# Rebalancing the expert-table transposes and value-row copies between the per-head loop and the query phase

A Trainium2 kernel in raw Bass, reviewed for correctness before it was run.

## The reference

~~~python
import math
import jax, jax.numpy as jnp
from jax import lax
import numpy as np
D_MODEL = 2048
BATCH = 1
SEQ = 512
DEPTH = 1
DEC_BATCH = 1
DEC_SEQ = 32
PAST_LEN = 256
CHUNK = 64
EPS = 1e-6
D_CONV = D_MODEL // 2
CONV_WIDTH = 31
CONV_STATE = CONV_WIDTH - 1
N_HEADS = 8
D_HEAD = 64
D_VHEAD = 2 * D_HEAD
D_ATTN = N_HEADS * D_VHEAD
ROPE_THETA = 10000.0
Q_BLOCK = 128
NEG_INF = -1e30
PEER_HEADS = 8
PEER_NKEYS = 128
PEER_EXPERTS = PEER_NKEYS * PEER_NKEYS
PEER_DKEY = 128
PEER_TOPK = 16
PEER_BLOCK = 128
OFF_GLU_A = 0
OFF_GLU_B = OFF_GLU_A + D_CONV
OFF_Q = OFF_GLU_B + D_CONV
OFF_K = OFF_Q + N_HEADS * 2 * D_HEAD
OFF_V = OFF_K + N_HEADS * 2 * D_HEAD
OFF_GATE_C = OFF_V + D_ATTN
OFF_GATE_A = OFF_GATE_C + D_MODEL
D_IN_PROJ = OFF_GATE_A + D_MODEL
kernel_name = "hybrid_conformer_diffattn_peer_stream_step"
def lambda_init(layer):
    return 0.8 - 0.6 * math.exp(-0.3 * layer)
def rms_norm(x, g):
    xf = x.astype(jnp.float32)
    y = xf * lax.rsqrt(jnp.mean(xf * xf, axis=-1, keepdims=True) + EPS)
    return (y * g.astype(jnp.float32)).astype(x.dtype)
def layer_norm(x, g, b):
    xf = x.astype(jnp.float32)
    mu = jnp.mean(xf, axis=-1, keepdims=True)
    var = jnp.mean(jnp.square(xf - mu), axis=-1, keepdims=True)
    y = (xf - mu) * lax.rsqrt(var + EPS)
    return (y * g.astype(jnp.float32) + b.astype(jnp.float32)).astype(x.dtype)
def rope(x, pos):
    half = D_HEAD // 2
    inv = ROPE_THETA ** (-jnp.arange(half, dtype=jnp.float32) / half)
    ang = pos.astype(jnp.float32)[:, None] * inv[None, :]
    cos = jnp.cos(ang)[:, None, None, :]
    sin = jnp.sin(ang)[:, None, None, :]
    xf = x.astype(jnp.float32)
    x1, x2 = xf[..., :half], xf[..., half:]
    return jnp.concatenate([x1 * cos - x2 * sin, x2 * cos + x1 * sin], axis=-1).astype(x.dtype)
def diff_core(q, k, v, mask, lam):
    s = jnp.einsum('bqhcd,bkhcd->bhcqk', q, k).astype(jnp.float32) * (D_HEAD ** -0.5)
    if mask is not None:
        s = jnp.where(mask[None, None, None], s, NEG_INF)
    p = jax.nn.softmax(s, axis=-1)
    a = p[:, :, 0] - lam * p[:, :, 1]
    return jnp.einsum('bhqk,bkhe->bqhe', a.astype(v.dtype), v)
def attn_branch(z, pos, k_past, v_past, p, lam_init):
    B_, T_, _ = z.shape
    q = z[..., OFF_Q:OFF_K].reshape(B_, T_, N_HEADS, 2, D_HEAD)
    k = z[..., OFF_K:OFF_V].reshape(B_, T_, N_HEADS, 2, D_HEAD)
    v = z[..., OFF_V:OFF_GATE_C].reshape(B_, T_, N_HEADS, D_VHEAD)
    q = rope(rms_norm(q, p['q_norm_g']), pos)
    k = rope(rms_norm(k, p['k_norm_g']), pos)
    f32 = jnp.float32
    lam = (jnp.exp(jnp.sum(p['lambda_q1'].astype(f32) * p['lambda_k1'].astype(f32)))
           - jnp.exp(jnp.sum(p['lambda_q2'].astype(f32) * p['lambda_k2'].astype(f32)))
           + lam_init)
    if k_past is None:
        nb = T_ // Q_BLOCK
        qb = jnp.moveaxis(q.reshape(B_, nb, Q_BLOCK, N_HEADS, 2, D_HEAD), 1, 0)
        k_chunk = jnp.arange(T_) // CHUNK
        def blk(args):
            qi, i = args
            q_chunk = (i * Q_BLOCK + jnp.arange(Q_BLOCK)) // CHUNK
            mask = k_chunk[None, :] <= q_chunk[:, None]
            return diff_core(qi, k, v, mask, lam)
        o = lax.map(blk, (qb, jnp.arange(nb)))
        o = jnp.moveaxis(o, 0, 1).reshape(B_, T_, N_HEADS, D_VHEAD)
    else:
        k_all = jnp.concatenate([k_past, k], axis=1)
        v_all = jnp.concatenate([v_past, v], axis=1)
        o = diff_core(q, k_all, v_all, None, lam)
    o = rms_norm(o, p['subln_g']) * (1.0 - lam_init)
    return o.reshape(B_, T_, D_ATTN), k, v
def conv_branch(z, conv_hist, p):
    glu = z[..., OFF_GLU_A:OFF_GLU_B] * jax.nn.sigmoid(z[..., OFF_GLU_B:OFF_Q])
    u = jnp.concatenate([conv_hist.astype(glu.dtype), glu], axis=1)
    w = p['conv_dw_w'].reshape(CONV_WIDTH, 1, D_CONV).astype(u.dtype)
    c = lax.conv_general_dilated(u, w, window_strides=(1,), padding='VALID',
                                 dimension_numbers=('NWC', 'WIO', 'NWC'),
                                 feature_group_count=D_CONV)
    c = c + p['conv_dw_b']
    c = layer_norm(c, p['conv_ln_g'], p['conv_ln_b'])
    c = c * jax.nn.sigmoid(c)
    return c @ p['w_conv_out'], u[:, -CONV_STATE:]
def peer(h, w_pq, sub_k1, sub_k2, u_tab, v_tab):
    B_, T_, D = h.shape
    flat = h.reshape(-1, D)
    n = flat.shape[0]
    nblk = -(-n // PEER_BLOCK)
    flat = jnp.pad(flat, ((0, nblk * PEER_BLOCK - n), (0, 0)))
    f32 = jnp.float32
    half = PEER_DKEY // 2
    def blk(xb):
        q = (xb @ w_pq).reshape(PEER_BLOCK, PEER_HEADS, PEER_DKEY).astype(f32)
        s1 = jnp.einsum('thd,nd->thn', q[..., :half], sub_k1.astype(f32))
        s2 = jnp.einsum('thd,nd->thn', q[..., half:], sub_k2.astype(f32))
        v1, i1 = lax.top_k(s1, PEER_TOPK)
        v2, i2 = lax.top_k(s2, PEER_TOPK)
        cand = (v1[..., :, None] + v2[..., None, :]).reshape(PEER_BLOCK, PEER_HEADS, PEER_TOPK * PEER_TOPK)
        cidx = (i1[..., :, None] * PEER_NKEYS + i2[..., None, :]).reshape(PEER_BLOCK, PEER_HEADS, PEER_TOPK * PEER_TOPK)
        sc, j = lax.top_k(cand, PEER_TOPK)
        idx = jnp.take_along_axis(cidx, j, axis=-1)
        g = jax.nn.softmax(sc, axis=-1)
        ue = u_tab[idx]
        ve = v_tab[idx]
        a = jnp.einsum('td,thkd->thk', xb, ue).astype(f32)
        wgt = (g * jax.nn.gelu(a, approximate=False)).astype(xb.dtype)
        return jnp.einsum('thk,thkd->td', wgt, ve)
    out = lax.map(blk, flat.reshape(nblk, PEER_BLOCK, D))
    return out.reshape(-1, D)[:n].reshape(B_, T_, D)
def layer(x, pos, conv_hist, k_past, v_past, p, lam_init):
    h = rms_norm(x, p['norm1_g'])
    z = h @ p['w_in']
    conv_out, conv_state = conv_branch(z, conv_hist, p)
    attn_o, k_new, v_new = attn_branch(z, pos, k_past, v_past, p, lam_init)
    attn_out = attn_o @ p['w_attn_out']
    merged = (jax.nn.sigmoid(z[..., OFF_GATE_C:OFF_GATE_A]) * conv_out
              + jax.nn.sigmoid(z[..., OFF_GATE_A:D_IN_PROJ]) * attn_out)
    x = x + merged @ p['w_out']
    h2 = rms_norm(x, p['norm2_g'])
    x = x + peer(h2, p['peer_wq'], p['peer_k1'], p['peer_k2'], p['peer_u'], p['peer_v'])
    return x, k_new, v_new, conv_state
def setup_inputs(seed: int = 0) -> dict:
    key = jax.random.key(seed)
    ks = jax.random.split(key, 32)
    nrm = jax.random.normal
    f = jnp.float32
    L = DEPTH
    return {
        'x_prompt': nrm(ks[0], (BATCH, SEQ, D_MODEL), f),
        'x_sample': nrm(ks[1], (DEC_BATCH, DEC_SEQ, D_MODEL), f),
        'cache_attn_k': nrm(ks[2], (L, DEC_BATCH, PAST_LEN, N_HEADS, 2, D_HEAD), f),
        'cache_attn_v': nrm(ks[3], (L, DEC_BATCH, PAST_LEN, N_HEADS, D_VHEAD), f),
        'state_conv': nrm(ks[4], (L, DEC_BATCH, CONV_STATE, D_CONV), f) * 0.5,
        'norm1_g': 1.0 + 0.02 * nrm(ks[5], (L, D_MODEL), f),
        'w_in': nrm(ks[6], (L, D_MODEL, D_IN_PROJ), f) * D_MODEL ** -0.5,
        'conv_dw_w': nrm(ks[7], (L, CONV_WIDTH, D_CONV), f) * CONV_WIDTH ** -0.5,
        'conv_dw_b': 0.02 * nrm(ks[8], (L, D_CONV), f),
        'conv_ln_g': 1.0 + 0.02 * nrm(ks[9], (L, D_CONV), f),
        'conv_ln_b': 0.02 * nrm(ks[10], (L, D_CONV), f),
        'w_conv_out': nrm(ks[11], (L, D_CONV, D_MODEL), f) * D_CONV ** -0.5,
        'q_norm_g': 1.0 + 0.02 * nrm(ks[12], (L, D_HEAD), f),
        'k_norm_g': 1.0 + 0.02 * nrm(ks[13], (L, D_HEAD), f),
        'lambda_q1': 0.1 * nrm(ks[14], (L, D_HEAD), f),
        'lambda_k1': 0.1 * nrm(ks[15], (L, D_HEAD), f),
        'lambda_q2': 0.1 * nrm(ks[16], (L, D_HEAD), f),
        'lambda_k2': 0.1 * nrm(ks[17], (L, D_HEAD), f),
        'subln_g': 1.0 + 0.02 * nrm(ks[18], (L, D_VHEAD), f),
        'w_attn_out': nrm(ks[19], (L, D_ATTN, D_MODEL), f) * D_ATTN ** -0.5,
        'w_out': nrm(ks[20], (L, D_MODEL, D_MODEL), f) * D_MODEL ** -0.5,
        'norm2_g': 1.0 + 0.02 * nrm(ks[21], (L, D_MODEL), f),
        'peer_wq': nrm(ks[22], (L, D_MODEL, PEER_HEADS * PEER_DKEY), f) * D_MODEL ** -0.5,
        'peer_k1': nrm(ks[23], (L, PEER_NKEYS, PEER_DKEY // 2), f) * (PEER_DKEY // 2) ** -0.5,
        'peer_k2': nrm(ks[24], (L, PEER_NKEYS, PEER_DKEY // 2), f) * (PEER_DKEY // 2) ** -0.5,
        'peer_u': nrm(ks[25], (L, PEER_EXPERTS, D_MODEL), f) * D_MODEL ** -0.5,
        'peer_v': nrm(ks[26], (L, PEER_EXPERTS, D_MODEL), f) * 0.5,
    }
def reference(x_prompt, x_sample, cache_attn_k, cache_attn_v, state_conv,
              norm1_g, w_in, conv_dw_w, conv_dw_b, conv_ln_g, conv_ln_b, w_conv_out,
              q_norm_g, k_norm_g, lambda_q1, lambda_k1, lambda_q2, lambda_k2, subln_g,
              w_attn_out, w_out, norm2_g, peer_wq, peer_k1, peer_k2, peer_u, peer_v):
    pos_p = jnp.arange(x_prompt.shape[1])
    pos_s = x_sample.shape[1] * 0 + PAST_LEN + jnp.arange(x_sample.shape[1])
    xp, xs = x_prompt, x_sample
    kp_l, vp_l, cp_l, ksl, vsl, csl = [], [], [], [], [], []
    for l in range(DEPTH):
        p = dict(norm1_g=norm1_g[l], w_in=w_in[l], conv_dw_w=conv_dw_w[l], conv_dw_b=conv_dw_b[l],
                 conv_ln_g=conv_ln_g[l], conv_ln_b=conv_ln_b[l], w_conv_out=w_conv_out[l],
                 q_norm_g=q_norm_g[l], k_norm_g=k_norm_g[l], lambda_q1=lambda_q1[l],
                 lambda_k1=lambda_k1[l], lambda_q2=lambda_q2[l], lambda_k2=lambda_k2[l],
                 subln_g=subln_g[l], w_attn_out=w_attn_out[l], w_out=w_out[l], norm2_g=norm2_g[l],
                 peer_wq=peer_wq[l], peer_k1=peer_k1[l], peer_k2=peer_k2[l],
                 peer_u=peer_u[l], peer_v=peer_v[l])
        li = lambda_init(l)
        zero_hist = jnp.zeros((xp.shape[0], CONV_STATE, D_CONV), xp.dtype)
        xp, kp, vp, cp = layer(xp, pos_p, zero_hist, None, None, p, li)
        xs, ks_, vs_, cs_ = layer(xs, pos_s, state_conv[l], cache_attn_k[l], cache_attn_v[l], p, li)
        kp_l.append(kp); vp_l.append(vp); cp_l.append(cp)
        ksl.append(ks_); vsl.append(vs_); csl.append(cs_)
    k_prompt = jnp.stack(kp_l); v_prompt = jnp.stack(vp_l); conv_prompt = jnp.stack(cp_l)
    k_sample = jnp.stack(ksl); v_sample = jnp.stack(vsl); conv_sample = jnp.stack(csl)
    return (xp, xs, k_prompt, v_prompt, conv_prompt, k_sample, v_sample, conv_sample)
_drawn_inputs = setup_inputs
def setup_inputs(seed=0):
    import zlib
    import numpy as np
    out = dict(_drawn_inputs(seed))
    spreads = {}
    factors = {'conv_ln_g': 7.93,
     'conv_ln_b': 8.538,
     'lambda_q1': 3.953,
     'subln_g': 2.691,
     'q_norm_g': 2.923,
     'k_norm_g': 2.78,
     'norm2_g': 2.754}
    for name, (base, spread) in spreads.items():
        noise = np.random.default_rng([zlib.crc32(name.encode()), seed]).standard_normal(out[name].shape)
        drawn = base * np.exp(spread * noise) if base else spread * noise
        out[name] = __import__('jax').numpy.asarray(drawn.astype(out[name].dtype))
    for name, factor in factors.items():
        out[name] = (out[name] * factor).astype(out[name].dtype)
    return out
~~~

## The kernel before

This version passed the check below.

Parts that the change does not touch are left out, as marked.

~~~python
import numpy as np
import concourse.bass as bass
from concourse import mybir
from concourse.alu_op_type import AluOpType as ALU
from contextlib import ExitStack
F32 = mybir.dt.float32
F32R = mybir.dt.float32r
U32 = mybir.dt.uint32
ACT = mybir.ActivationFunctionType
AX = mybir.AxisListType
P = 128
TP, TS = 512, 32
T = TP + TS
HT = T // 2
PAST = 256
DM = 2048
NH = 8
DH = 64
KD = DM // P
KC = 8
TAPS = 31
HIST = TAPS - 1
CHUNK = 64
EPS = 1e-6
LAM0 = 0.8 - 0.6
TOPK = 16
NKEY = 128
UNITW = 2048
NZ, NA, NC_, NO, NQ, NU, NV = 72, 8, 8, 16, 8, 128, 128
U_ATT = NZ
U_OUT = NZ + NA + NC_
U_PQ = U_OUT + NO
U_PU = U_PQ + NQ
U_PV = U_PU + NU
UNITS = U_PV + NV
ZPH = 9
QT = TP // P
STEPS = QT + 1
UZ = 24
Q_TURNS = (1, 1, 1, 1, 2, 2, 0, 0)
OUT_TURNS = (2, 2, 2, 2, 1, 2, 1, 2, 1, 2, 1, 2, 1, 2, 1, 0)
TURNS = (2, 2, 2, 2, 1, 1, 1, 1, 1, 1, 2, 2, 2, 1, 1, 1, 2, 1)
GRP = 8
NGRP = NKEY // GRP
GB = 16
GT = 128
BT = 32
NT = T - GT - BT
A0, B0 = T - GT, NT
BG = P // BT
NGB = NT // GB
SA = NKEY
SB = NKEY // BG
SLOTS = SA + SB
TAIL_DOTS = (2, 2, 2, 2, 2, 1, 1, 1, 1, 1, 1)
V_SLOTS = (8, 12, 12, 12) + (11, 10) * 5 + (11, 0)
NG = 3
DOTS = 12
LOOP_SLOTS = 21
U_G0 = 42
BU = 3
TILES = ((A0, GT), (B0, BT), (0, P), (P, P), (2 * P, P))
TOPK_UNITS = 8
TT = 5
C_COS, C_SIN, C_ID, C_BLK, C_PERM, C_ONES, C_NEG, C_END = np.cumsum([0, TP, TP, P, P, P, P, 64]).tolist()
L_IOTA, L_IOTA16, L_BLK16, L_END = np.cumsum([0, P, 16, P]).tolist()
(P_G1, P_G2, P_CW, P_CB, P_LG, P_LB, P_QG, P_KG, P_SUB, P_END) = np.cumsum(
    [0, KD, KD, NH * TAPS, NH, NH, NH, 1, 1, 1]).tolist()
S_EPS, S_NLAM, S_SUB, S_MX, S_NM, S_SUM, S_RC, S_C1, S_L, S_END = 0, 1, 2, 4, 6, 8, 10, 12, 14, 18
class Count:
    def __init__(self, sem):
        self.sem, self.base, self.n = sem, 0, 0
    def by(self, ins, k=1):
        self.n += k
        return ins.then_inc(self.sem, k)
    def value(self):
        return self.base + self.n
    def loop(self, i, per):
        self.outer, self.per = self.base + self.n, per
        self.base, self.n = i * per + self.outer, 0
    def endloop(self, rounds):
        assert self.n == self.per, (self.n, self.per)
        self.base, self.n = self.outer + rounds * self.per, 0
def build(nc, w_all, x_t, consts, late, params, lams, keys_t, past_k, past_v, hist,
          y_t, k_t, v_n, cst_p, cst_s):
    ctx = ExitStack()
    with ctx:
        base = (nc.sbuf_base + 31) // 32 * 32
# ... lines 89 to 98 left out
        BIG = 2 * KD * T * 4
        HALF = BIG // 2
# ... lines 101 to 111 left out
        MT = misc.at
        MEND = top
# ... lines 114 to 191 left out
        GO = ag.at
# ... lines 193 to 223 left out
        PA = ctx.enter_context(nc.psum_tensor("PA", [P, 4, 512], F32))
        pair = [PA[:, 0:2, :], PA[:, 2:4, :]]
        ST = ctx.enter_context(nc.psum_tensor("ST", [P, 4, 512], F32))
        S, TO = ST[:, 0:2, :], ST[:, 2:4, :]
        h2_g = acc_g = PA[:, :, :].rearrange("p a n -> p (a n)")
        h2_bg = h2_b[:, :, :].rearrange("p a n -> p (a n)")
        PV = [p[:, :, 0:HT] for p in pair]
        UA = [PA[:, 2 * n, 0:NT] for n in range(2)]
        PD = [ST[:, k, 0:NT] for k in range(2)]
        PB = [ST[:, 2:4, 0:NT], ST[:, 0:2, 0:NT]]
        PB_end = [ST[:, 2:4, NT:NT + P], ST[:, 0:2, NT:NT + P]]
        SV, TOV = S[:, :, 0:HT], TO[:, :, 0:HT]
        def two(ap):
            return ap.rearrange("p (a b) -> p a b", a=2)
        gate_scr = nc.dram_tensor("gate_scr", (2 * KD, P, T), F32, kind="Internal").ap()
        x2_scr = nc.dram_tensor("x2_scr", (KD, P, T), F32, kind="Internal").ap()
        a_scr = nc.dram_tensor("a_scr", (NKEY, P, T), F32, kind="Internal").ap()
        g_scr = nc.dram_tensor("g_scr", (NGB, P, NKEY, GB), F32, kind="Internal").ap()
        c_scr = nc.dram_tensor("c_scr", (KC, P, T), F32, kind="Internal").ap()
        o_scr = nc.dram_tensor("o_scr", (KC, P, T), F32, kind="Internal").ap()
        u_rows = nc.dram_tensor("u_rows", (NKEY, 4, 32, 4, DM // 4), F32, kind="Internal").ap()
        v_rows = nc.dram_tensor("v_rows", (NGRP, GRP, P, DM), F32, kind="Internal").ap()
        def sem(name):
            return ctx.enter_context(nc.semaphore(name))
# ... lines 248 to 291 left out
        h2t_ready, h2t_taken, a_g_ready = sem("h2t_ready"), sem("h2t_taken"), sem("a_g_ready")
        acc_g_ready, acc_g_turned, acc_g_added = sem("acc_g_ready"), sem("acc_g_turned"), sem("acc_g_added")
        acc_b_ready, acc_b_turned, b_sum_ready, h2b_spread = sem("acc_b_ready"), sem("acc_b_turned"), sem("b_sum_ready"), sem("h2b_spread")
        def slot(j):
            return j if j < SLOTS else (j - SLOTS + SA) % SLOTS
        def slots_at(g, n):
            c, first = V_SLOTS[g], sum(V_SLOTS[:g])
            per = [1 if c else 0] * GRP
            for x in (0, 7, 1, 2)[:max(c - GRP, 0)]:
                per[x] += 1
            first += sum(per[:n])
            return list(range(first, first + per[n]))
        block = ctx.enter_context(nc.Block())
        @block.sync
        def _(sp):
            def load_w(pairno, slot):
                sp.dma_start(raw[:, slot, :], w_all[bass.ds(pairno * 2 + slot, 1)].rearrange("a p n -> p (a n)"))\
                    .then_inc(w_loaded[slot], 16)
            for s in (av_ready, conv_done, cstate_stored, norm_done, v_stored, tr_ready, exp_done, k_stored, sc_ready,
                      o_ready, at_ready, *gate_stored, *a_stored, *g_stored, *x2_stored,
                      *u_stored, c_stored, o_stored):
                sp.sem_inc(s, 1)
            for i in range(4):
                sp.dma_start(xs[:, 4 * i:4 * i + 4, :], x_t[:, 4 * i:4 * i + 4, :]).then_inc(x_loaded[i], 16)
                if i == 1:
                    load_w(0, 0)
            load_w(0, 1)
            def rows_at(v, g0, n):
                cols = DM // GRP
                sp.dma_start(v_rows[bass.ds(v + g0, 1), :, :, n * cols:(n + 1) * cols].rearrange("a c p j -> p (a c) j"),
                             w_all[bass.ds(v * GRP + (g0 * GRP + n + U_PV), 1)].rearrange("a p (c j) -> (a p) c j", c=GRP))\
                    .then_inc(rows_stored, 16)
            def u_load(hp, i):
                sp.dma_start(u_in[:, i % 2, :], w_all[bass.ds(hp * UZ + (i + U_PU), 1)].rearrange("a p n -> p (a n)"))\
                    .then_inc(u_loaded[i % 2], 16)
            def u_store(hp, i):
                for q in range(4):
                    sp.dma_start(u_rows[bass.ds(hp * UZ + i, 1), :, :, q, :].rearrange("a b i n -> i (a b) n"),
                                 u_out[32 * q:32 * q + 32, i % 2, :].rearrange("p (b n) -> p b n", b=4)).then_inc(u_stored[i % 2], 16)
            def z_loads(hp):
                for r in range(2):
                    h = hp * 2 + r
                    for i in range(ZPH):
                        n = r * ZPH + i
                        sp.wait_ge(lo_ready, hp * (2 * ZPH) + (n + 1))
                        load_w(hp * ZPH + (n // 2 + 1), n % 2)
                        for k in range(2):
                            if k < TURNS[n]:
                                t = sum(TURNS[:n]) + k
                                sp.wait_ge(u_turned, hp * UZ + (t + 1))
                                if t < UZ:
                                    u_load(hp, t)
                                if t >= 2:
                                    u_store(hp, t - 2)
                        if i == 1:
                            sp.wait_ge(av_ready, h * STEPS + 1)
                            sp.dma_start(pk[:, :], past_k[bass.ds(h, 1)].rearrange("a p n -> p (a n)"))\
                                .then_inc(past_loaded, 16)
                            sp.wait_ge(cstate_stored, h * 32 + 1)
                            sp.dma_start(pv[:, :, :], past_v[bass.ds(h, 1)].rearrange("a p b n -> p (a b) n"))\
                                .then_inc(past_loaded, 16)
                        if i == 2:
                            sp.wait_ge(conv_done, h + 1)
                            sp.dma_start(u[:, HIST + TP:HIST + TP + HIST],
                                         hist[bass.ds(h, 1)].rearrange("a p n -> p (a n)")).then_inc(hist_loaded, 16)
                        if i == 5:
                            sp.wait_ge(norm_done, h * 3 + 3)
                            sp.dma_start(k_t[bass.ds(h, 1)].rearrange("a p n -> p (a n)"), kn_t[:, :])\
                                .then_inc(k_stored, 16)
                            sp.wait_ge(v_ready, h + 1)
                            sp.dma_start(v_n[0:TP, bass.ds(h, 1), :].rearrange("(b p) a n -> p b (a n)", p=P), v_tok[:, :, :])\
                                .then_inc(v_stored, 16)
                            sp.dma_start(v_n[TP:T, bass.ds(h, 1), :].rearrange("p a n -> p (a n)"), v_smp[0:TS, :])\
                                .then_inc(v_stored, 16)
                        if i == 7:
                            sp.wait_ge(glu_ready, h + 1)
                            sp.dma_start(cst_p[bass.ds(h, 1)].rearrange("a p n -> p (a n)"), u[:, TP:TP + HIST])\
                                .then_inc(cstate_stored, 16)
                            o = HIST + TP + TS
                            sp.dma_start(cst_s[bass.ds(h, 1)].rearrange("a p n -> p (a n)"), u[:, o:o + HIST])\
                                .then_inc(cstate_stored, 16)
            sp.wait_ge(xlo_ready, KD)
            sp.wait_ge(stat_ready, 1)
            with sp.Fori(0, NH // 2) as hp:
                z_loads(hp)
            for s in u_stored:
                sp.wait_ge(s, 64 * UZ * NH // 4 + 1)
            sp.wait_ge(o_stored, 16 * (NH - 1) + 1)
            sp.wait_ge(c_stored, 32 * (NH - 1) + 1)
            sp.dma_start(o_lo[:, 0:NH - 1, :].bitcast(F32), o_scr[0:NH - 1].rearrange("c p n -> p c n")).then_inc(o_loaded, 16)
            sp.wait_ge(c_stored, 32 * NH + 1)
            sp.dma_start(c_all[:, :, :], c_scr.rearrange("c p n -> p c n")).then_inc(c_loaded, 16)
            sp.wait_ge(o_stored, 16 * NH + 1)
# ... lines 385 to 399 left out
            with sp.Fori(0, NA // 2) as v:
                merge_loads(v, KD, 0)
                for n in range(GRP // 2):
                    rows_at(v, 0, n)
            with sp.Fori(0, NC_ // 2) as v:
                merge_loads(v, 0, KD)
                for n in range(GRP // 2, GRP):
                    rows_at(v, 0, n)
            sp.wait_ge(m_taken, 2 + 2 * KD)
            def u2_load(j, into=u2_in):
                sp.dma_start(into[:, j % 2, :], w_all[UZ * NH // 2 + j + U_PU].rearrange("p n -> p n")).then_inc(u_loaded[j % 2], 16)
            def u2_store(j, out=u2_out):
                for q in range(4):
                    sp.dma_start(u_rows[UZ * NH // 2 + j, :, :, q, :].rearrange("b i n -> i b n"),
                                 out[32 * q:32 * q + 32, j % 2, :].rearrange("p (b n) -> p b n", b=4)).then_inc(u_stored[j % 2], 16)
            def u2_follow(m):
                for j in range(sum(OUT_TURNS[:m]), sum(OUT_TURNS[:m + 1])):
                    sp.wait_ge(u_turned, UZ * NH // 2 + 2 + j + 1)
                    if j + 2 < sum(OUT_TURNS):
                        u2_load(j + 2)
                    u2_store(j)
            for j in range(2):
                u2_load(j)
            for m in range(NO):
                sp.wait_ge(lo_ready, m + 1 + U_OUT)
                load_w(m // 2 + (U_OUT // 2 + 1), m % 2)
                sp.wait_ge(x2_ready, m + 1)
                sp.dma_start(xt[:, m % 2, :], x_t[:, m, :]).then_inc(xt_loaded[m % 2], 16)
                if m > 1:
                    u2_follow(m - 2)
            for m in range(NO - 2, NO):
                u2_follow(m)
            sp.wait_ge(unit_done, NZ + NO)
            sp.dma_start(ksb[:, :], keys_t).then_inc(late_loaded, 16)
            sp.dma_start(late_sb[:, :], late).then_inc(late_loaded, 16)
            def pq_pu_loads(lo_, hi_, rows=None):
                with sp.Fori(lo_, hi_) as v:
                    for n in range(2):
                        if rows:
                            rows(v, n)
                        sp.wait_ge(lo_ready, v * 2 + (n + 1 + U_PQ))
                        load_w(v + (U_PQ // 2 + 1), n)
            def rows_late(v, g, n):
                cols = DM // GRP
                sp.dma_start(v_rows[g, :, :, bass.ds((v * 2 + n) * cols, cols)].rearrange("c p j -> p c j"),
                             w_all[bass.ds(v * 2 + (n + g * GRP + U_PV), 1)].rearrange("a p (c j) -> (a p) c j", c=GRP))\
                    .then_inc(rows_stored, 16)
            def rows_half(v, g):
                cols = DM // GRP
                sp.dma_start(v_rows[g, :, :, bass.ds(v * cols, cols)].rearrange("c p j -> p c j"),
                             w_all[bass.ds(v + (g * GRP + U_PV), 1)].rearrange("a p (c j) -> (a p) c j", c=GRP))\
                    .then_inc(rows_stored, 16)
            g_end = (NQ + U_G0 + BU * NGB) // 2 + 1
            j3 = sum(OUT_TURNS)
            for j in range(j3, j3 + 2):
                u2_load(j, u3_in)
            for m in range(NQ):
                for k in range(2):
                    rows_at(m // 2, NGRP // 4, GRP // 2 + 2 * (m % 2) + k)
                sp.wait_ge(lo_ready, m + 1 + U_PQ)
                load_w(m // 2 + (U_PQ // 2 + 1), m % 2)
                for j in range(j3 + sum(Q_TURNS[:m - 1]), j3 + sum(Q_TURNS[:m])) if m else ():
                    sp.wait_ge(u_turned, UZ * NH // 2 + 2 + j + 1)
                    if j + 2 < j3 + sum(Q_TURNS):
                        u2_load(j + 2, u3_in)
                    u2_store(j, u3_out)
            pq_pu_loads(NQ // 2, GRP, lambda v, n: [rows_at(v, NGRP // 4, GRP // 2 + 2 * n + k) for k in range(2)])
            for g in range(NGRP // 4):
                b0 = GRP + 4 * g
                pq_pu_loads(b0, b0 + 4, lambda v, n: (rows_late(v - b0, 3 * NGRP // 4 + g, n), rows_half(v - b0, NGRP // 4 + 2 * g + n)))
            pq_pu_loads(GRP + NGRP, g_end)
            for s in g_stored:
                sp.wait_ge(s, 16 * NGB // 2 + 1)
            for s in a_stored:
                sp.wait_ge(s, 16 * GRP // 2 + 1)
            sp.wait_ge(oh_ready, NGB * 4)
            sp.wait_ge(grp_done, NGB * 4)
            def load_a(g, h):
                sp.dma_start(a_st[:, 4 * h:4 * h + 4, :], a_scr[bass.ds(g * GRP + 4 * h, 4), :, 0:NT].rearrange("c p n -> p c n"))\
                    .then_inc(al_loaded, 16)
            def load_g(g, h):
                b = slice(h * NGB // 2, (h + 1) * NGB // 2)
                sp.dma_start(gl_st[:, b, :, :].rearrange("p b c n -> p b (c n)"),
                             g_scr[b, :, bass.ds(g * GRP, GRP), :].rearrange("b p c n -> p b (c n)"))\
                    .then_inc(gl_loaded, 16)
            def load_ag_part(n):
                c, b = slice(2 * n, 2 * n + 2), slice(n * NGB // 4, (n + 1) * NGB // 4)
                sp.dma_start(a_st[:, c, :], a_scr[c, :, 0:NT].rearrange("c p n -> p c n")).then_inc(ag0_loaded, 16)
                sp.dma_start(gl_st[:, b, :, :].rearrange("p b c n -> p b (c n)"),
                             g_scr[b, :, 0:GRP, :].rearrange("b p c n -> p b (c n)")).then_inc(ag0_loaded, 16)
            for v in range(g_end, (NQ + NU) // 2):
                for n in range(2):
                    if 2 <= 2 * (v - g_end) + n < 6:
                        load_ag_part(2 * (v - g_end) + n - 2)
                    sp.wait_ge(lo_ready, v * 2 + (n + 1 + U_PQ))
                    load_w(v + (U_PQ // 2 + 1), n)
            for s in x2_stored:
                sp.wait_ge(s, 16 * KD // 2 + 1)
            sp.wait_ge(w_prepped, 2)
            for s in a_stored:
                sp.wait_ge(s, 16 * GRP + 1)
            for h in range(2):
                load_g(1, h)
                load_a(1, h)
            def load_unit(g, n):
                sp.wait_ge(lo_ready, g * GRP + (n + 1 + U_PV))
                load_w(g * (GRP // 2) + (U_PV // 2 + 1 + n // 2), n % 2)
            def load_group(g, now, then):
                for n in range(GRP):
                    load_unit(g, n)
                    if now and n == 0:
                        sp.wait_ge(w_prepped, g * 2 + 1)
                        load_a(g + 1, 0)
                    if now and n == 1:
                        load_g(g + 1, 1)
                    if now and n == 2:
                        sp.wait_ge(w_prepped, g * 2 + 2)
                        load_a(g + 1, 1)
                    if then and n == 7:
                        sp.wait_ge(w_multed, g * 2 + 2)
                        load_g(g + 2, 0)
            load_group(0, False, True)
            for s in a_stored:
                sp.wait_ge(s, 16 * NU // 2 + 1)
            with sp.Fori(1, NGRP - 2) as g:
                load_group(g, True, True)
            def load_x2(n):
                sp.dma_start(gb[:, :, :], x2_scr[2 * n:2 * n + 2, :, 0:NT].rearrange("a p n -> p a n")).then_inc(xr_loaded, 16)
            def store_y(d0, d1):
                sp.wait_ge(acc_added, 2 + (NGRP - 1) * GRP + (d1 + 1) // 2 + d1 // KD)
                sp.dma_start(y_t[d0:d1].rearrange("a p n -> p a n"), acc[:, d0:d1, :]).then_inc(y_stored, 16)
            load_x2(0)
            sp.wait_ge(acc_b_turned, 2)
            sp.dma_start(xg_res[:, :, :], x2_scr[:, :, NT:T].rearrange("c p n -> p c n")).then_inc(xg_loaded, 16)
            load_group(NGRP - 2, True, False)
            for n in range(GRP):
                if n < GRP - 2:
                    load_unit(NGRP - 1, n)
                if n:
                    sp.wait_ge(xr_taken, n)
# ... lines 540 to 606 left out
        def _(act):
# ... lines 608 to 751 left out
            for s in u_stored:
                act.wait_ge(s, 64 * (NKEY - sum(Q_TURNS)) // 2 + 1)
            for k in range(KD):
                act.wait_ge(h2_scaled, k + 1)
# ... lines 756 to 825 left out
            def v_halves(g, b, more, his):
                for n in range(his):
                    act.wait_ge(tile_done, g * KD + (2 * n + 2 + 4 * NA))
                    hi(g * (GRP // 2) + (U_PV // 2 + 1 + n // 2), n % 2)
                    if more and n in (4, 5):
                        c = slice(4 * (n - 4), 4 * (n - 3))
                        act.wait_ge(w_multed, g * 2 + (n - 3))
                        act.activation(wt_hi[1 - b][:, c, :], a_st[:, c, :], ACT.Copy).then_inc(w_cast, 1)
            with act.Fori(0, NGRP // 2 - 1) as v:
                for b in range(2):
                    v_halves(v * 2 + b, b, True, GRP)
            v_halves(NGRP - 2, 0, True, GRP)
            v_halves(NGRP - 1, 1, False, GRP - 2)
        @block.vector
        def _(dve):
            V = nc.vector
# ... lines 842 to 866 left out
            def split(un, slot):
                dve.wait_ge(hi_ready, un + 1)
                dve.wait_ge(lo_ready, un)
                V.tensor_tensor(w_lo[:, slot, :], raw[:, slot, :], w_hi[:, slot, :].bitcast(F32), ALU.subtract)\
                    .then_inc(lo_ready, 1)
            def turn(hp, i):
                dve.wait_ge(u_loaded[i % 2], hp * (8 * UZ) + 16 * (i // 2 + 1))
                dve.wait_ge(u_stored[i % 2], hp * (32 * UZ) + (64 * (i // 2) + 1))
                V.transpose(u_out[:, i % 2, :].rearrange("p (b k j) -> p k b j", b=4, k=KD), u_in[:, i % 2, :])\
                    .then_inc(u_turned, 1)
            def turn2(j, into=u2_in, out=u2_out):
                i = UZ * NH // 2 + j
                dve.wait_ge(u_loaded[i % 2], 16 * (i // 2 + 1))
                dve.wait_ge(u_stored[i % 2], 64 * (i // 2) + 1)
# ... lines 881 to 972 left out
                                dve.wait_ge(c_stored, h * 32 + 1)
                            dst = (c_tp if a == 0 else c_ts)[:, :]
                            ins = V.scalar_tensor_tensor(dst, src, cw, xg[:, a:b], ALU.mult, ALU.add)
                            (own.by(ins) if a == 0 else ins.then_inc(conv_done, 1))
            def o_norm(h):
                dve.wait_ge(std_ready, h * 3 + 5)
                own.by(V.reciprocal(rstd[:, :], rstd[:, :]))
                settle()
                own.by(V.tensor_tensor(oraw[:, :], oraw[:, :], rstd[:, :], ALU.mult))
                settle()
                sub = sm[:, S_SUB:S_SUB + 1]
                ohi = o_hi[:, bass.ds(h, 1), :].rearrange("p a n -> p (a n)")
                own.by(V.tensor_scalar(ohi, oraw[:, :], sub, None, ALU.mult))
                settle()
                V.scalar_tensor_tensor(o_lo_st[:, :], oraw[:, :], sub,
                                       ohi.bitcast(F32), ALU.mult, ALU.subtract).then_inc(norm_done, 1)
            per_head = 2 * 6 + 4 * STEPS + QT + 1 + (2 * TAPS - 1) + 3
            with dve.Fori(0, NH // 2) as hp:
                own.loop(hp, 2 * per_head)
                turns = iter(range(UZ))
                for r in range(2):
                    h = hp * 2 + r
                    g = h * STEPS
                    for i in range(3):
                        turn(hp, next(turns))
                        evac(hp, r, i)
                        turn(hp, next(turns))
                        if i < 2:
                            rope(h, i)
                    for s in range(2):
                        att_max(g + s, s)
                        if s > 0:
                            turn(hp, next(turns))
                        att_mix(g + s, s)
                        if s == 0:
                            turn(hp, next(turns))
                        evac(hp, r, s + 3)
                    glu(h, (r + 4) % 2)
                    taps(h, 0, 2)
                    for s in range(2, STEPS):
                        w = 2 + 8 * (s - 2)
                        att_max(g + s, s)
                        turn(hp, next(turns))
                        taps(h, w, w + 2)
                        att_mix(g + s, s)
                        taps(h, w + 2, w + 6)
                        if r == 1 and s == 3:
                            turn(hp, next(turns))
                        evac(hp, r, s + 3)
                        taps(h, w + 6, w + 8)
                    if r == 0:
                        turn(hp, next(turns))
                    taps(h, 2 + 8 * (STEPS - 2), TAPS)
                    evac(hp, r, 8)
                    o_norm(h)
            own.endloop(NH // 2)
            dve.wait_ge(av_ready, NH * STEPS + 1)
            dve.wait_ge(v_stored, NH * 32 + 1)
            dve.wait_ge(cstate_stored, NH * 32 + 1)
            own.by(V.memset(csq[:, :], 0.0))
            settle()
            def att_tile(v, n, k):
                ct = v * 4 + (2 * n + k)
                dve.wait_ge(tile_done, ct + 1)
                dve.wait_ge(gt_loaded[k], v * 32 + (16 * n + 16))
                V.scalar_tensor_tensor(two(m1[:, bass.ds(ct, 1), :].rearrange("p a n -> p (a n)")), two(gt[:, k, :]), 1.0,
                                       PV[k], ALU.add, ALU.mult).then_inc(m_taken, 1)
            with dve.Fori(0, NA // 4) as v:
                own.loop(v, 12)
                for n in range(2):
                    for k in range(2):
                        ct = v * 4 + (2 * n + k)
                        att_tile(v, n, k)
                        dve.wait_ge(mean_ready, 1)
                        c = c_all[:, bass.ds(ct, 1), :].rearrange("p a n -> p (a n)")
                        own.by(V.scalar_tensor_tensor(two(c), SV, -1.0 / (KC * P), two(c), ALU.mult, ALU.add))
                        settle()
                        own.by(V.tensor_tensor(ctmp[:, :], c, c, ALU.mult))
                        settle()
                        own.by(V.tensor_tensor(csq[:, :], csq[:, :], ctmp[:, :], ALU.add))
                        settle()
            own.endloop(NA // 4)
            V.tensor_copy(ctmp[:, :], csq[:, :]).then_inc(csq_ready, 1)
            dve.wait_ge(lnstd_ready, 1)
            own.by(V.reciprocal(lnr[:, :], lnr[:, :]))
            settle()
            with dve.Fori(0, NA // 4) as v:
                own.loop(v, 8)
                for n in range(2):
                    for k in range(2):
                        ct = v * 4 + (2 * n + k)
                        c = c_all[:, bass.ds(ct, 1), :].rearrange("p a n -> p (a n)")
                        V.tensor_tensor(ly[:, :], c, lnr[:, :], ALU.mult).then_inc(ly_ready, 1)
                        att_tile(v + NA // 4, n, k)
# ... lines 1067 to 1125 left out
            for m in range(NQ):
                dve.wait_ge(unit_done, m + 1 + NZ + NO)
                V.tensor_copy(two(qp[:, m, :]), PV[m % 2]).then_inc(qp_ready, 1)
                if m == 1:
                    split(U_PQ + 2, 0)
                for j in range(sum(OUT_TURNS) + sum(Q_TURNS[:m]), sum(OUT_TURNS) + sum(Q_TURNS[:m + 1])):
                    turn2(j, u3_in, u3_out)
            iota = late_sb[:, L_IOTA:L_IOTA + NKEY]
# ... lines 1134 to 1254 left out
            def some_dot(v, i):
                dot(v, i, h2_bg if isinstance(v, int) and v * DOTS + i >= SA else h2_g)
            def g_round(v, more):
                def next_hot(gq):
# ... lines 1259 to 1263 left out
                for b in range(2):
                    for i in range(BU):
                        split(un + (BU * b + i), (BU * b + i + 1) % 2)
                        some_dot(v, next(dots))
                        next_hot(4 * b + i)
                        some_dot(v, next(dots))
                    next_hot(4 * b + 3)
            for gq in range(4):
# ... lines 1272 to 1314 left out
            def residual(n):
                dve.wait_ge(xr_loaded, 16 * (n + 1))
                dve.wait_ge(acc_added, (NGRP - 2) * GRP + (n + 3))
                V.tensor_tensor(acc[:, 2 * n:2 * n + 2, 0:NT], gb[:, :, :], acc[:, 2 * n:2 * n + 2, 0:NT], ALU.add)\
                    .then_inc(xr_taken, 1)
# ... lines 1320 to 1345 left out
            def group(g, g0, v, more, splits, pre=None, first=False, last=False):
                parity = g0 % 2
                for n in range(GRP):
                    q = g * GRP + n
                    dve.wait_ge(acc_added, q + 1)
                    if last:
                        dve.wait_ge(xr_taken, n + 1)
                    if pre and n in pre:
                        pre[n]()
                    if last and n == GRP - 1:
                        add(q, n, first, 0)
                        add(q, n, first, 1)
                    else:
                        add(q, n, first)
                    if more and n in (5, 6):
                        dve.wait_ge(w_cast, g * 2 + (n - 4))
                        weighed_lo(1 - parity, n - 5)
# ... lines 1363 to 1365 left out
                    if n < splits:
                        split(g * GRP + (n + U_PV + 2), n % 2)
                    if more and n == 3:
                        dve.wait_ge(al_loaded, g * 32 + 32)
                        dve.wait_ge(gl_loaded, g * 32 + 32)
                    if more and n in (3, 4):
                        weigh(n - 3).then_inc(w_multed, 1)
                    for s in here[1:]:
                        gather_add(s, v)
                    if last and n < GRP - 1:
                        residual(n + 1)
            own.by(V.tensor_tensor(b_sum[:, :], ident_v[:, 0:BT], ident_v[:, BT:2 * BT], ALU.add))
# ... lines 1378 to 1381 left out
            for g in range(4):
                group(g, g, 0, True, GRP, {0: b_handed, 2: lambda: b_back(2), 3: lambda: b_back(3)} if g == 3 else None, first=(g == 0))
            with dve.Fori(0, (NGRP - 6) // 2) as v:
                own.loop(v, 0)
                for b in range(2):
                    group(v * 2 + (b + 4), b + 4, v, True, GRP)
            own.endloop((NGRP - 6) // 2)
            def hand_over():
                dve.wait_ge(row_taken, 2 * SLOTS)
                V.tensor_copy(rows[0][:, :], acc_g).then_inc(acc_g_ready, 1)
            def take_back():
# ... lines 1393 to 1396 left out
                V.tensor_tensor(acc[:, :, B0:A0], acc[:, :, B0:A0], xg_res[:, :, 0:BT], ALU.add).then_inc(acc_g_added, 1)
            group(NGRP - 2, NGRP - 2, 0, True, GRP)
            hand_over()
            residual(0)
            group(NGRP - 1, NGRP - 1, 0, False, GRP - 2, {2: take_back}, last=True)
        @block.tensor
        def _(pe):
            mm = nc.tensor.matmul
            def product(out, slot, w0, ks, rhs_hi, rhs_lo, hooks=None):
                last = None
                n = len(ks)
                for x, k in enumerate(ks):
                    wh = w_hi[:, slot, (w0 + x) * P:(w0 + x + 1) * P]
                    wl = w_lo[:, slot, (w0 + x) * P:(w0 + x + 1) * P]
                    for y, (a, b) in enumerate(((wh, rhs_hi), (wh, rhs_lo), (wl, rhs_hi))):
                        for f in range(2):
                            rhs = (b(k) if callable(b) else b[:, k, :])[:, f * HT:(f + 1) * HT]
                            last = mm(out[:, f, :], a, rhs, start=(x == 0 and y == 0), stop=(x == n - 1 and y == 2))
                    if hooks and x in hooks:
                        hooks[x]()
                return last
# ... lines 1418 to 1533 left out
            def merge_unit(v, n, unit0, rhs_hi, rhs_lo, hooks=None):
                pe.wait_ge(lo_ready, v * 2 + (n + 1 + NZ + unit0))
                for k in range(2):
                    pe.wait_ge(m_taken, v * 4 + (2 * n + k + 1 + 2 * unit0))
                    product(PV[k], n, KC * k, range(KC), rhs_hi, rhs_lo, hooks and hooks[k]).then_inc(tile_done, 1)
            def o_lows(k):
                return o_lo[:, k, :] if k < NH - 1 else o_lo_st[:, :]
# ... lines 1541 to 1545 left out
            for ks in (range(KC - 1), range(KC - 1, KC)):
                for t in range(2):
                    if ks[0] == 0 and t == 1:
                        pe.wait_ge(zb_full, NZ + 2)
                    elif ks[0] > 0 and t == 0:
                        pe.wait_ge(norm_done, 3 * NH + 1)
                    for k in ks:
                        for a, b, f, y in last_head(k):
                            last = mm(PV[t][:, f, :], a[:, 0, (KC * t + k) * P:(KC * t + k + 1) * P], b,
                                      start=(k == 0 and y == 0), stop=(k == KC - 1 and y == 2))
                    if ks[0] > 0:
                        last.then_inc(tile_done, 1)
# ... lines 1558 to 1594 left out
            for k in range(KD):
                pe.wait_ge(h2_ready, k + 1)
                for n in range(2):
                    wh, wl = (w[:, n, k * P:(k + 1) * P] for w in (w_hi, w_lo))
                    for y, (a, b) in enumerate(((wh, h2_hi), (wh, h2_lo), (wl, h2_hi))):
                        for f in range(2):
                            last = mm(PV[n][:, f, :], a, b[:, k, f * HT:(f + 1) * HT],
                                      start=(k == 0 and y == 0), stop=(k == KD - 1 and y == 2))
                    if k == KD - 1:
                        last.then_inc(unit_done, 1)
# ... lines 1605 to 1611 left out
            def u_unit(v, n, dst, hooks=None):
                pe.wait_ge(lo_ready, v * 2 + (n + 1 + U_PU))
                pe.wait_ge(ab_full, v * 2 + (n + 1))
                for k in range(KD):
                    wh, wl = (w[:, n, k * P:(k + 1) * P] for w in (w_hi, w_lo))
                    for y, (a, b) in enumerate(((wh, h2_hi), (wh, h2_lo), (wl, h2_hi))):
                        last = mm(dst[n], a, b[:, k, 0:NT], start=(k == 0 and y == 0), stop=(k == KD - 1 and y == 2))
                    if hooks and k in hooks:
                        hooks[k]()
                last.then_inc(unit_done, 1)
# ... lines 1622 to 1686 left out
            def v_group(g, b, at=None):
                pe.wait_ge(w_prepped, g * 2 + 2)
                for n in range(GRP):
                    pe.wait_ge(lo_ready, g * GRP + (n + 1 + U_PV))
                    pe.wait_ge(acc_added, g * GRP + (n + 1))
                    if at and n in at:
                        at[n]()
                    for k in range(2):
                        last = None
                        for c in range(GRP):
                            o = (c * 2 + k) * P
                            wh, wl = w_hi[:, n % 2, o:o + P], w_lo[:, n % 2, o:o + P]
                            for y, (a, r_) in enumerate(((wh, wt_hi), (wh, wt_lo), (wl, wt_hi))):
                                last = mm(PB[n % 2][:, k, :], a, r_[b][:, c, :], start=(c == 0 and y == 0), stop=(c == GRP - 1 and y == 2))
                        last.then_inc(tile_done, 1)
            def b_turn(n):
# ... lines 1703 to 1714 left out
            for g in range(1, 4):
                v_group(g, g % 2, {n: lambda n=n: b_turn(n) for n in (2, 3)} if g == 3 else None)
            with pe.Fori(2, NGRP // 2 - 1) as v:
                for b in range(2):
                    v_group(v * 2 + b, b)
            v_group(NGRP - 2, 0)
            v_group(NGRP - 1, 1, {1: acc_g_turn})
def _constants():
    half = DH // 2
    inv = (10000.0 ** (-np.arange(half, dtype=np.float32) / half)).astype(np.float32)
    ang = np.arange(TP, dtype=np.float32)[None, :] * np.tile(inv, P // half)[:, None]
# ... lines 1726 to 1749 left out
def kernel(**inputs):
# ... lines 1751 to 1765 left out
    w_all[U_PU:U_PV] = a["peer_u"][0].reshape(NU, P, KD, P).transpose(0, 3, 2, 1).reshape(NU, P, UNITW)
    w_all[U_PV:] = a["peer_v"][0].reshape(NGRP, GRP, P, 8, DM // 8).transpose(0, 3, 2, 1, 4).reshape(NV, P, UNITW)
    x = np.concatenate([a["x_prompt"][0], a["x_sample"][0]], axis=0)
    x_t = np.ascontiguousarray(x.T.reshape(KD, P, T).transpose(1, 0, 2))
    consts, late = _constants()
    params = np.concatenate([
# ... lines 1772 to 1774 left out
        np.tile(a["q_norm_g"][0], 2)[:, None], np.tile(a["k_norm_g"][0], 2)[:, None], a["subln_g"][0][:, None]], axis=1)
# ... lines 1776 to 1786 left out
    aps = {k: nc.dram_tensor(k, v.shape, mybir.dt.from_np(v.dtype), kind="ExternalInput").ap() for k, v in arrays.items()}
    aps |= {k: nc.dram_tensor(k, s, F32, kind="ExternalOutput").ap() for k, s in outs.items()}
# ... lines 1789 to 1798 left out
~~~

## The change

The per-head loop now transposes 23 expert-table units per trip of two heads instead of 24. The four units this frees move to the query-projection phase, where `Q_TURNS` grows from 8 to 12. In exchange, the 16 value-row copies that sat in the query phase move into the per-head loop at the units listed in `Z_COPIES`, four per trip. The aim is to even out DMA and vector-engine load across the two phases while doing the same total work.

~~~diff
--- before.py
+++ after.py
@@ -35,12 +35,13 @@
 UNITS = U_PV + NV
 ZPH = 9
 QT = TP // P
 STEPS = QT + 1
-UZ = 24
-Q_TURNS = (1, 1, 1, 1, 2, 2, 0, 0)
+UZ = 23
+Q_TURNS = (2, 2, 2, 2, 2, 1, 1, 0)
+Z_COPIES = (5, 7, 14, 16)
 OUT_TURNS = (2, 2, 2, 2, 1, 2, 1, 2, 1, 2, 1, 2, 1, 2, 1, 0)
-TURNS = (2, 2, 2, 2, 1, 1, 1, 1, 1, 1, 2, 2, 2, 1, 1, 1, 2, 1)
+TURNS = (2, 2, 2, 2, 1, 1, 1, 1, 1, 1, 2, 2, 1, 1, 1, 1, 2, 1)
 GRP = 8
 NGRP = NKEY // GRP
 GB = 16
 GT = 128
@@ -334,8 +335,10 @@
                     for i in range(ZPH):
                         n = r * ZPH + i
                         sp.wait_ge(lo_ready, hp * (2 * ZPH) + (n + 1))
                         load_w(hp * ZPH + (n // 2 + 1), n % 2)
+                        if n in Z_COPIES:
+                            rows_at(hp, NGRP // 4, GRP // 2 + Z_COPIES.index(n))
                         for k in range(2):
                             if k < TURNS[n]:
                                 t = sum(TURNS[:n]) + k
                                 sp.wait_ge(u_turned, hp * UZ + (t + 1))
@@ -453,10 +456,8 @@
             j3 = sum(OUT_TURNS)
             for j in range(j3, j3 + 2):
                 u2_load(j, u3_in)
             for m in range(NQ):
-                for k in range(2):
-                    rows_at(m // 2, NGRP // 4, GRP // 2 + 2 * (m % 2) + k)
                 sp.wait_ge(lo_ready, m + 1 + U_PQ)
                 load_w(m // 2 + (U_PQ // 2 + 1), m % 2)
                 for j in range(j3 + sum(Q_TURNS[:m - 1]), j3 + sum(Q_TURNS[:m])) if m else ():
                     sp.wait_ge(u_turned, UZ * NH // 2 + 2 + j + 1)
@@ -1015,10 +1016,8 @@
                         turn(hp, next(turns))
                         taps(h, w, w + 2)
                         att_mix(g + s, s)
                         taps(h, w + 2, w + 6)
-                        if r == 1 and s == 3:
-                            turn(hp, next(turns))
                         evac(hp, r, s + 3)
                         taps(h, w + 6, w + 8)
                     if r == 0:
                         turn(hp, next(turns))
~~~

## The check

The check is the build for the chip, then a run in the instruction-level simulator with its race detector on. The run must end, and the outputs must be finite and agree with the reference within bounds. The ways it can end:

A. it passes
B. a data race: two accesses to the same memory (SBUF, PSUM or DRAM) that nothing orders, a PSUM bank conflict among them
C. a semaphore race: a wait that different increments can meet, or an increment or clear that is not ordered with a wait and can change what the wait sees
D. deadlock or hang: instructions wait on each other for ever, whether the build finds the cycle, the simulator stops, or the run times out
E. NaN or inf turns up in an output or on the way
F. wrong values: finite, but they differ from the reference by more than the check allows
G. a read of memory that was never written or still holds another tile's data, or an access out of bounds
H. the build refuses the kernel: no space, an operand or instruction that the hardware rules do not allow, or a check of the builder such as low-precision accumulation
I. the chip stops the program with an error

## The review, before the run

**Totals.** Transposes before: 4·24 + 24 + 8 = 128. After: 4·23 + 24 + 12 = 128. `sum(TURNS)` is 25 = UZ + 2, so every load and every trailing store is still issued. The vector engine calls `next(turns)` 12 times for r = 0 (6+2+3+1) and 11 times for r = 1, which is 23, so the iterator does not run out. `turn` increments `u_turned`, not `own`, so `per_head` still holds.

**Row copies.** The old calls covered v = 0..3, n = 4..7. The new `rows_at(hp, NGRP // 4, GRP // 2 + Z_COPIES.index(n))` covers hp = 0..3 and the same n. That is the same 16 blocks of `v_rows` and the same `rows_stored` total. `rows_at` is defined before `z_loads`. The source is an input, and no other visible write targets those blocks.

**Query phase.** Turns j = 24..35 are loaded two ahead and stored one m later. The m = 7 pass stores the last one (index 11). The `lo_ready` values that SP waits for appear reachable before the turns that depend on them.

**Trip 0 pacing.** Load t waits for turn t−2 because `u_turned` starts at 2. For the new `TURNS`, each load falls at a unit whose `lo_ready` is met before the vector engine needs it. Turn 22, for example, needs load 22 at n = 16.

**Least trusted: two-slot counting across trips.** Buffers and semaphores are chosen by `i % 2`, with i restarting at 0 each trip. UZ is now odd, so i = 0..22 gives 12 uses of slot 0 and 11 of slot 1. The waits still assume an even split:

`dve.wait_ge(u_loaded[i % 2], hp * (8 * UZ) + 16 * (i // 2 + 1))`
`dve.wait_ge(u_stored[i % 2], hp * (32 * UZ) + (64 * (i // 2) + 1))`

With UZ = 24 the bases are 192 and 768, which are exactly 12 loads and 12 stores. With UZ = 23 they are 184 and 736, or 11.5 of each. At hp = 0 the base is zero, so the first trip is unaffected.

At hp = 1, i = 1:
- `u_loaded[1]` holds 11·16 = 176 after trip 0. Load (1,1) brings it to 192, but the wait asks for 200.
- The next slot-1 load is t = 3. SP reaches it only after `sp.wait_ge(u_turned, hp * UZ + (t + 1))`, that is 27, which is turn (1,1) itself.
- `u_stored[1]` holds 1 + 11·64 = 705 and the wait asks for 737. The next slot-1 store follows the same turn.

So the vector engine waits for a load that SP will issue only after the vector engine's turn. `u_load` and `u_store` are the only visible incrementers in the loop. No initial credit can exist on `u_loaded`, since the trip-0 wait of 16 must mean load 0. PE and ACT then starve behind those two engines.

Even without this, `sp.wait_ge(s, 64 * UZ * NH // 4 + 1)` after the loop asks for 2945. Slot 1 would hold only 64·44 + 1 = 2817.

**Slot 0, one turn earlier.** At hp = 1, i = 0 the wait is `u_stored[0]` ≥ 737, while all of trip 0's stores give 769. Two of the four stores of unit 22 may still be reading `u_out[:, 0, :]` when the transpose overwrites it, and any two of the four satisfy the wait. `u_loaded[0]` ≥ 200 also falls midway through a load (192 to 208). The Trainium skill's DMA page says an intermediate semaphore value does not tell which bytes have landed.

A strict detector could therefore report a data or semaphore race just before the stall. In time, about 13 taps plus `evac` and `o_norm` lie between turn 22 and turn (1,0). The stores have probably finished by then, and the load issued behind them must be seen first. The stall one turn later is certain.

**Numerics, shapes, PSUM.** These are untouched.

Chances: A 1%, B 17%, C 18%, D 60%, E 1%, F 1%, G 1%, H 1%, I 0%.

Forecast: D

## The result

The version failed with a semaphore race.

~~~text
SemaphoreRace: DVE (I-26114) waits for semaphore $205 u_loaded0 >= 200, which can be met part-way through SP (I-215) (incremented it to 208): on hardware the wait may pass before all of it has landed.
~~~

## The repair

A later version passed the same check. Against the failing version:

~~~diff
--- before.py
+++ after.py
@@ -30,23 +30,23 @@
 U_ATT = NZ
 U_OUT = NZ + NA + NC_
 U_PQ = U_OUT + NO
 U_PU = U_PQ + NQ
 U_PV = U_PU + NU
 UNITS = U_PV + NV
 ZPH = 9
 QT = TP // P
 STEPS = QT + 1
-UZ = 23
-Q_TURNS = (2, 2, 2, 2, 2, 1, 1, 0)
-Z_COPIES = (5, 7, 14, 16)
+UZ = 24
+Q_TURNS = (2, 2, 2, 1, 1, 0, 0, 0)
+Z_COPIES = (5, 15)
 OUT_TURNS = (2, 2, 2, 2, 1, 2, 1, 2, 1, 2, 1, 2, 1, 2, 1, 0)
-TURNS = (2, 2, 2, 2, 1, 1, 1, 1, 1, 1, 2, 2, 1, 1, 1, 1, 2, 1)
+TURNS = (2, 2, 2, 2, 1, 1, 1, 1, 1, 1, 2, 2, 2, 1, 1, 1, 2, 1)
 GRP = 8
 NGRP = NKEY // GRP
 GB = 16
 GT = 128
 BT = 32
 NT = T - GT - BT
 A0, B0 = T - GT, NT
 BG = P // BT
 NGB = NT // GB
@@ -453,18 +453,21 @@
                              w_all[bass.ds(v + (g * GRP + U_PV), 1)].rearrange("a p (c j) -> (a p) c j", c=GRP))\
                     .then_inc(rows_stored, 16)
             g_end = (NQ + U_G0 + BU * NGB) // 2 + 1
             j3 = sum(OUT_TURNS)
             for j in range(j3, j3 + 2):
                 u2_load(j, u3_in)
             for m in range(NQ):
                 sp.wait_ge(lo_ready, m + 1 + U_PQ)
                 load_w(m // 2 + (U_PQ // 2 + 1), m % 2)
+                if m < NQ // 2:
+                    for k in range(2):
+                        rows_at(m, NGRP // 4, GRP // 2 + 2 + k)
                 for j in range(j3 + sum(Q_TURNS[:m - 1]), j3 + sum(Q_TURNS[:m])) if m else ():
                     sp.wait_ge(u_turned, UZ * NH // 2 + 2 + j + 1)
                     if j + 2 < j3 + sum(Q_TURNS):
                         u2_load(j + 2, u3_in)
                     u2_store(j, u3_out)
             pq_pu_loads(NQ // 2, GRP, lambda v, n: [rows_at(v, NGRP // 4, GRP // 2 + 2 * n + k) for k in range(2)])
             for g in range(NGRP // 4):
                 b0 = GRP + 4 * g
                 pq_pu_loads(b0, b0 + 4, lambda v, n: (rows_late(v - b0, 3 * NGRP // 4 + g, n), rows_half(v - b0, NGRP // 4 + 2 * g + n)))
@@ -1011,18 +1014,20 @@
                     glu(h, (r + 4) % 2)
                     taps(h, 0, 2)
                     for s in range(2, STEPS):
                         w = 2 + 8 * (s - 2)
                         att_max(g + s, s)
                         turn(hp, next(turns))
                         taps(h, w, w + 2)
                         att_mix(g + s, s)
                         taps(h, w + 2, w + 6)
+                        if r == 1 and s == 3:
+                            turn(hp, next(turns))
                         evac(hp, r, s + 3)
                         taps(h, w + 6, w + 8)
                     if r == 0:
                         turn(hp, next(turns))
                     taps(h, 2 + 8 * (STEPS - 2), TAPS)
                     evac(hp, r, 8)
                     o_norm(h)
             own.endloop(NH // 2)
             dve.wait_ge(av_ready, NH * STEPS + 1)
~~~

## Which parts matter

Each of these was run through the same check:

- only the part of the repair at lines 39 to 43 (from `UZ = 23`) of the failing version: deadlocked ("DeadlockException: Deadlock detected! / simulate(): machine quiescent with 9 timeline(s) still parked — deadlock: /   core 0 I-12689: parked on SemWait { wait: SyncWait { sync_type: semaphore, id: 124, ant_name: Some("sq_ready"), wait_mode: sem_ge_imm, wait_value: Some(7), wait_reg: None }, receive_overhead_ns: 12 }")
- only the part of the repair at lines 462 to 462 (from `for j in range(j3 + sum(Q_TURNS[:m - 1]), j3 + sum(Q_TURNS[:m])) if m `) of the failing version: failed with a semaphore race, as before
- only the part of the repair at lines 1020 to 1020 (from `evac(hp, r, s + 3)`) of the failing version: was refused by the build ("StopIteration:  /   line 1790, in kernel: build(nc, **aps) /   line 840, in build: @block.vector")
- the repair without its part at lines 39 to 43 (from `UZ = 23`) of the failing version: was refused by the build ("StopIteration:  /   line 1793, in kernel: build(nc, **aps) /   line 843, in build: @block.vector")
- the repair without its part at lines 462 to 462 (from `for j in range(j3 + sum(Q_TURNS[:m - 1]), j3 + sum(Q_TURNS[:m])) if m `) of the failing version: deadlocked ("DeadlockException: Deadlock detected! / simulate(): machine quiescent with 5 timeline(s) still parked — deadlock: /   core 0 I-22484: parked on SemWait { wait: SyncWait { sync_type: semaphore, id: 103, ant_name: Some("lo_ready"), wait_mode: sem_ge_imm, wait_value: Some(243), wait_reg: None }, receive_overhead_ns: 12 }")
- the repair without its part at lines 1020 to 1020 (from `evac(hp, r, s + 3)`) of the failing version: deadlocked ("DeadlockException: Deadlock detected! / simulate(): machine quiescent with 9 timeline(s) still parked — deadlock: /   core 0 I-12697: parked on SemWait { wait: SyncWait { sync_type: semaphore, id: 124, ant_name: Some("sq_ready"), wait_mode: sem_ge_imm, wait_value: Some(7), wait_reg: None }, receive_overhead_ns: 12 }")

## Why

The fault is `UZ = 23` in a scheme that needs an even count. `turn`, `u_load` and `u_store` choose a slot with `i % 2`, and `i` restarts at 0 in every trip of the loop over `hp`. With 24 units each slot gets 12 loads per trip, and the base `hp * (8 * UZ)` is 192 = 12·16. With 23 units slot 0 gets 12 loads and slot 1 gets 11, while the base is 184, which is 11.5 loads. Neither slot's count agrees with it.

The tool's numbers follow:

- In trip 0, units 0, 2, …, 22 load slot 0. `u_loaded[0]` ends at 12·16 = 192.
- In trip 1, SP loads unit 0. This is the thirteenth increment of 16, taking the count from 192 to 208.
- The vector engine's first turn of trip 1 waits for 1·184 + 16·(0 + 1) = 200.

No other trip gives 200. At hp = 0, and in `turn2`, the waits are multiples of 16. At hp = 2 the base is already 368. So the reported wait is trip 1, unit 0, and it lies halfway through the load it stands for. It is the first line of `turn`, so it is reported before the `u_stored` wait below it. That wait has the same flaw: it asks for 737, while the stores end at 1 + 12·64 = 769, so unit 22's four stores need not all have ended.

One turn later the arithmetic gives a hang, had the run gone on (not run). Slot 1 holds 176 after trip 0 and 192 after load (1,1), and unit 1 waits for 200. SP's next slot-1 load, t = 3, comes after its wait for `u_turned` ≥ 27, which needs turn (1,1) itself.

**The repair.** Three pieces together remove the cause:

- `UZ = 24`, which makes the bases whole multiples again, 192 for loads and 768 for stores.
- `TURNS` with 26 steps, so that all 24 loads and the two trailing stores are issued.
- The restored `turn(hp, next(turns))` under `if r == 1 and s == 3`, so that the vector engine makes 24 turns.

`Q_TURNS` falling back to 8 turns keeps the total at 4·24 + 24 + 8 = 128. This is a cure: every `u_loaded` wait in `turn` and `turn2` now names the end of a whole load, and every `u_stored` wait there the initial 1 or the end of a unit's four stores.

The constants without the extra turn deadlock, both alone and in the repair without its part at line 1020. By the code, SP in trip 0 at n = 17 waits for `u_turned` ≥ 26, but 2 + 23 turns give 25. That wait stands in SP's code before load (1,0). The vector engine, past its 23 turns, waits at the first turn of trip 1 for `u_loaded[0]` ≥ 208 and sees 192. Each then waits for the other. The printed line names only `sq_ready`, whose code is left out. The extra turn without `UZ = 24` is refused with StopIteration: 24 calls on `range(23)`.

The copies at line 462 have no part in the race. Alone they leave it as before. By the count of copies they are needed because `Z_COPIES` shrinks to two, which moves 8 copies back to the query phase. Without them the run deadlocks on `lo_ready` ≥ 243, which is `U_PV` + 3, the third value unit. That fits a shortage on `rows_stored`, whose wait is not shown.

No run isolates `Z_COPIES`. The smaller repair, the three pieces and 8 query turns with `Z_COPIES = (5, 7, 14, 16)` kept and no copies at line 462, is not run.

## On a chip

Yes: the Trainium skill's DMA page says that a DMA's engines post their increments separately and that a value short of the full 16 does not tell which bytes have landed, so the wait for 200 could pass at 8 of 16 and `V.transpose` could read stale bytes of `u_in`. By the code's arithmetic the next turn then hangs, waiting for 200 on a semaphore that stays at 192 (not run).

## The review in hindsight

The review named the cause: the odd `UZ`, the `i % 2` slots and the half-step bases. It even wrote that "`u_loaded[0]` ≥ 200 also falls midway through a load (192 to 208)", which is the tool's message. It chose D instead.

The step that went wrong is the weighing at the end: "The stores have probably finished by then, and the load issued behind them must be seen first. The stall one turn later is certain." This judges the partial wait by how the simulated time would probably fall. The message speaks of a wait that "can be met part-way", which is a matter of values. Whether the bytes had in fact landed does not excuse it.

The time argument also covered only the stores. Nothing was offered to close the wait on the load, which is the first line of `turn`.

Order decided the letter, and the review had it: unit 0 of trip 1 comes before unit 1 of trip 1. A wait for 200 against a count that steps from 192 to 208 is a fault in itself, one turn ahead of the stall. Taking the earlier fault as the first failure would have given C.

## What to carry to other kernels

When a change alters the number of items per trip, check that the count divides evenly over every slot chosen by an index that restarts each trip, and recompute each wait's base from the increments that slot really receives. Check that a wait on a DMA's semaphore equals the initial count or a value at which a whole transfer has ended; one between two such values can be met part-way through a transfer that the waiter has not yet waited for, however the simulated time falls. This is not a sufficient check: where two transfers in flight share a semaphore, increments of the later one can fill the count before the earlier one has landed. The trip count, the issuing engine's schedule and the consumer's calls must change together: here restoring only some of them gave a deadlock or a refused build.
